# Hybrid attention, retention and mLSTM layer with routed experts

A Trainium2 kernel in Tile, and a series of changes to it. Each change is traced through the code, then its result is given.

The kernel projects 512 tokens into an attention, a retention and an mLSTM branch, merges the three under sigmoid gates, normalizes the result and sends it through 32 experts with top-4 routing. Most projection weights arrive by DMA in 2048-column pages and are split into high and low parts, and each product with them is accumulated from three matmul terms in PSUM. The pages `fp` and `rp` are fixed SBUF buffers that successive phases reuse through views, while the PSUM pools `acc` and `mxp` hold four one-bank tiles each and `sm` holds short-lived SBUF tiles. The four heads of `retention` and of `mlstm` are handled by Python loops that unroll at build time. Semaphore waits are derived from the order in which the code issues accesses to the same bytes, so the reader of a page gets what the last earlier line wrote there.

## The inputs

The reference program's inputs, by name, type and shape:

~~~text
x: float32 [1, 512, 1024]
w_in: float32 [1, 1024, 8712]
ret_gn: float32 [1, 512]
ml_conv_w: float32 [1, 4, 512]
ml_conv_b: float32 [1, 512]
ml_wq: float32 [1, 128, 4, 4]
ml_wk: float32 [1, 128, 4, 4]
ml_wv: float32 [1, 128, 4, 4]
ml_bi: float32 [1, 4]
ml_bf: float32 [1, 4]
ml_gn: float32 [1, 512]
ml_skip: float32 [1, 512]
w_branch: float32 [1, 3, 512, 1024]
w_out: float32 [1, 1024, 1024]
ln1_g: float32 [1, 1024]
ln1_b: float32 [1, 1024]
w_router: float32 [1, 1024, 32]
b_router: float32 [1, 32]
w_gate: float32 [1, 32, 1024, 1024]
b_gate: float32 [1, 32, 1024]
w_up: float32 [1, 32, 1024, 1024]
b_up: float32 [1, 32, 1024]
w_down: float32 [1, 32, 1024, 1024]
b_down: float32 [1, 32, 1024]
ln2_g: float32 [1, 1024]
ln2_b: float32 [1, 1024]
~~~

## The kernel

This version passes the check below. Parts that the changes do not touch are left out, as marked.

~~~python
import math
from contextlib import ExitStack
import concourse.bass as bass
import concourse.tile as tile
from concourse import mybir
from concourse.bass import ds
from concourse._compat import with_exitstack
F32 = mybir.dt.float32
F32R = mybir.dt.float32r
BF = mybir.dt.bfloat16
I32 = mybir.dt.int32
U32 = mybir.dt.uint32
AF = mybir.ActivationFunctionType
OP = mybir.AluOpType
AX = mybir.AxisListType
S = 512
D = 1024
E = 32
FF = 1024
NT = S // 128
EPS = 1e-5
ALPHA = 2.0 ** 0.25
LIM = 7.0
SALPHA = 1.702
SIGLIM = 1.0 / (1.0 + math.exp(-LIM * SALPHA))
CUTS = (512, 512, 704, 1024, 1024)
CUT = 5
NORM2 = (), (0, 1), (2, 3)
PAGE, NF, NR = 2048, 12, 8
C = 96
NB = 24
@with_exitstack
def hybrid_layer(ctx: ExitStack, tc: tile.TileContext, A, out, dbg=None):
    nc = tc.nc
    V, SC, PE, PO = nc.vector, nc.scalar, nc.tensor, nc.gpsimd
    cst = ctx.enter_context(tc.tile_pool(name="cst", bufs=1))
    sm = ctx.enter_context(tc.tile_pool(name="sm", bufs=2))
    acc = ctx.enter_context(tc.tile_pool(name="acc", bufs=4, space=bass.MemoryType.PSUM))
    mxp = ctx.enter_context(tc.tile_pool(name="mxp", bufs=4, space=bass.MemoryType.PSUM))
    dram = ctx.enter_context(tc.tile_pool(name="dram", bufs=1, space=bass.MemoryType.DRAM))
    fp = [cst.tile([128, PAGE], F32, tag=f"f{i}", name=f"f{i}") for i in range(NF)]
    rp = [cst.tile([128, PAGE], F32R, tag=f"r{i}", name=f"r{i}") for i in range(NR)]
    xes = ExitStack()
    xpool = xes.enter_context(tc.tile_pool(name="xpool", bufs=1, reuse_waits="tile"))
    xp = [xpool.tile([128, PAGE], F32R, name=f"x{i}") for i in range(4)]
    def v3(t, a, n=PAGE):
        return t[:, 0:n].rearrange("p (a b) -> p a b", a=a)
    def ps(name):
        return mxp.tile([128, 512], F32, tag="mx", name=name)
    def pa(name):
        return acc.tile([128, 512], F32, tag="acc", name=name)
    def t512(name):
        return sm.tile([128, 512], F32, tag="t512", name=name, bufs=3)
    uid = [0]
    raws = [fp[0], fp[1]]
    HALF = PAGE // 2
# ... lines 57 to 60 left out
    def next_page():
        raws.append(raws.pop(0))
        return raws[-1]
    def load(src, a, n=PAGE):
        t = v3(next_page(), a, n)
        nc.sync.dma_start(t, src)
        return t
    def split_to(hi, lo, src):
        a = SC.activation(hi, src, AF.Copy)
        last_split[:] = [a.ins, V.tensor_tensor(lo, src, hi.bitcast(F32), op=OP.subtract).ins]
    def split(raw, a, n=PAGE):
        got = []
        for i in range(2):
            hi, lo = (v3(t[nspl[0] % len(t)], a // 2, n // 2) for t in (his, los))
            nspl[0] += 1
            split_to(hi, lo, raw[:, i * (a // 2):(i + 1) * (a // 2)])
            got.append((hi, lo))
        return got
    def mm3(po, lh, ll, rh, rl, ks, first=True, last=True):
        n = 0
        for l, r in ((lh, rh), (lh, rl), (ll, rh)):
            for k in ks:
                PE.matmul(po, l(k), r(k), start=first and n == 0, stop=last and n == 3 * len(ks) - 1)
                n += 1
    ident = cst.tile([128, 128], F32, name="ident")
    pcol = cst.tile([128, 32], F32, name="pcol")
    hb = cst.tile([4, 2], F32, name="hb")
    mhalf = cst.tile([128, 4], F32, name="mhalf")
# ... lines 89 to 93 left out
    def first_w(i):
        s = slice(4 * i, 4 * i + 4)
        nc.sync.dma_start(wraw[:, s], A["w_aq"][0][:, s])
    def first_x(k, n):
        nc.sync.dma_start(xraw[k // 4][:, k % 4:k % 4 + n], A["xT"][:, k:k + n, :])
    XP = ((0, 1), (1, 1), (2, 2), (4, 2), (6, 2))
# ... lines 100 to 113 left out
    def xh(k, s=slice(0, 512)):
        return xhi[k // 4][:, k % 4, s]
    def xl(k, s=slice(0, 512)):
        return xlo[k // 4][:, k % 4, s]
    def blk(b):
        return slice(128 * b, 128 * b + 128)
    def mm_cols(p, w, s):
        for i, (hi, lo) in enumerate(w):
            mm3(p, lambda k: hi[:, k - 4 * i, s], lambda k: lo[:, k - 4 * i, s], xh, xl, range(4 * i, 4 * i + 4),
                first=i == 0, last=i == 1)
    def gemm_cols(name, nt, evac, w0=None):
        for c in range(nt // 2):
            w = w0 if w0 and c == 0 else split(load(A[name][c], 8), 8)
            for j in range(2):
                p = pa(f"p_{name}_{c}_{j}")
                mm_cols(p, w, blk(j))
                evac(2 * c + j, p)
    def mm_rows(p, w, lh, ll, start=True, part=None, n=None):
        for i, (hi, lo) in enumerate(w):
            if part in (None, i):
                mm3(p, lh, ll, lambda k: hi[:, k - 2 * i, :], lambda k: lo[:, k - 2 * i, :], range(2 * i, 2 * i + 2),
                    first=start and i == 0, last=i == (n or len(w)) - 1)
    def gemm_rows(name, g, tok, evac):
        w = sum((split(load(A[name][2 * g + kh], 4), 4) for kh in range(2)), [])
        for tb in range(NT):
            p = pa(f"p_{name}_{g}_{tb}")
            s = tok(tb)
            mm_rows(p, w, lambda k: xh(k, s), lambda k: xl(k, s))
            evac(tb, p)
    aqk = [fp[2 + g].rearrange("p (h w t) -> p h w t", h=2, w=2) for g in range(3)]
    def evac_aqk(which):
        def f(t, p):
            g, hp = divmod(t, 2)
            o = aqk[g][:, hp, which, :]
            if g == 0:
                SC.activation(o, p, AF.Copy)
            else:
                SC.activation(o.rearrange("p (z l) -> p z l", z=4), p.rearrange("p (l z) -> p z l", z=4), AF.Copy)
        return f
# ... lines 153 to 159 left out
    UNITS = [(0, 0, 0, 128)] + [(0, n, 128 + 256 * (n - 1), 256) for n in (1, 2, 3)]
# ... lines 161 to 163 left out
    def att_scores(h):
        hp, hh = divmod(h, 2)
        if hh == 0:
            nmx[hp] = sm.tile([128, 3, 4, 2], F32, tag="nmx", name=f"nmx{hp}")
            sums[hp] = sm.tile([128, 3, 4, 2], F32, tag="sums", name=f"sums{hp}")
# ... lines 169 to 171 left out
        q0, k0 = aqk[0][r, hp, 0, :], aqk[0][r, hp, 1, :]
        pA = ps(f"sA{h}")
        PE.matmul(pA[:, 0:128], q0[:, 0:128], k0[:, 0:128], start=True, stop=True)
        PE.matmul(pA[:, 128:384], q0[:, 128:256], k0[:, 0:256], start=True, stop=True)
        pB = ps(f"sB{h}")
        for n in (2, 3):
            PE.matmul(pB[:, 256 * (n - 2):256 * (n - 1)], q0[:, blk(n)], k0[:, 128 * n - 128:128 * n + 128],
# ... lines 179 to 183 left out
        for g in (1, 2):
            p = ps(f"sz{g}_{h}")
            q, k = aqk[g][r, hp, 0, :], aqk[g][r, hp, 1, :]
            for u in range(4):
# ... lines 188 to 199 left out
    def att_weights(hp):
        mx = nmx[hp]
        lse = sm.tile([128, 3, 4, 2], F32, tag="lse", name=f"lse{hp}")
# ... lines 203 to 206 left out
        for g in range(3):
            p = ps(f"lr{g}_{hp}")
            for u in range(4):
                PE.transpose(p[0:2, blk(u) if g == 0 else slice(u, 512, 4)], lse[:, g, u, :], ident)
            V.tensor_copy(R[:, g, :], p[0:2, :])
        V.tensor_tensor(m, R[:, 0, :], R[:, 1, :], op=OP.max)
# ... lines 213 to 218 left out
        V.tensor_tensor(m, m, R[:, 1, :], op=OP.add)
        p = ps(f"lt{hp}")
        for u in range(4):
            PE.transpose(p[:, 2 * u:2 * u + 2], m[:, blk(u)], ident[0:2, 0:2])
            PE.transpose(p[:, 8 + 2 * u:10 + 2 * u], m[:, u:512:4], ident[0:2, 0:2])
        c = cc[hp] = sm.tile([128, 3, 4, 2], F32, tag="ac", name=f"ac{hp}")
        pt = p[:, 0:16].rearrange("p (g u h) -> p g u h", g=2, u=4)
        for g in range(3):
            V.tensor_tensor(c[:, g], mx[:, g], pt[:, min(g, 1)], op=OP.add)
        SC.activation(c, c, AF.Exp, scale=-1.0)
        for hh in range(2):
            e = ex[2 * hp + hh]
            for g, u, o, w in UNITS:
                V.tensor_scalar(e[:, o:o + w], e[:, o:o + w], c[:, g, u, hh:hh + 1], None, op0=OP.mult)
    av = [v3(fp[2 + g], 4) for g in range(3)]
    TODO = [(0, 0, 0, blk(0))]
    TODO += [(0, n - 1 + d, 128 + 256 * (n - 1) + 128 * d, blk(n)) for n in (1, 2, 3) for d in range(2)]
    TODO += [(g, u, 896 + 512 * (g - 1) + 128 * u, slice(u, 512, 4)) for g in (1, 2) for u in range(4)]
    def att_out(h, yh, yl):
        e = ex[h]
        py = ps(f"ay{h}")
        for q in range(0, 15, 4):
            part = TODO[q:q + 4]
            pt = ps(f"pt{h}_{q}")
            for i, (_, _, o, _) in enumerate(part):
                PE.transpose(pt[:, blk(i)], e[:, o:o + 128], ident)
            et = t512(f"et{h}_{q}")
            n = 128 * len(part)
            SC.activation(et[:, :n], pt[:, :n], AF.Copy)
            for i, (g, b, _, cols) in enumerate(part):
                PE.matmul(py[:, cols], av[g][:, b, blk(h)], et[:, blk(i)],
                          start=q + i == 0, stop=q + i == 14, skip_group_check=True)
        split_to(yh[:, h, :], yl[:, h, :], py)
    for h in range(4):
        att_scores(h)
    for hp in range(2):
        att_weights(hp)
    for g in range(3):
        tok = blk if g == 0 else (lambda u: slice(u, 512, 4))
        gemm_rows("w_av", g, tok, lambda tb, p, g=g: SC.activation(av[g][:, tb, :], p, AF.Copy))
    yr4 = [v3(rp[i], 4) for i in (0, 1, 2, 3)]
    for h in range(4):
        att_out(h, yr4[0], yr4[1])
    rqk = fp[5].rearrange("p (w h t) -> p w h t", w=2, h=2)
    gemm_cols("w_rq", 2, lambda t, p: SC.activation(rqk[:, 0, t, :], p, AF.Copy))
    gemm_cols("w_rk", 2, lambda t, p: SC.activation(rqk[:, 1, t, :], p, AF.Copy))
    rv = v3(fp[6], 4)
    gemm_rows("w_rv", 0, blk, lambda tb, p: SC.activation(rv[:, tb, :], p, AF.Copy))
    srg = v3(fp[8], 4)
    def evac_rg(t, p):
        SC.activation(srg[:, t, :], p, AF.Sigmoid)
        V.tensor_tensor(srg[:, t, :], srg[:, t, :], p, op=OP.mult)
    gemm_cols("w_rg", 4, evac_rg)
    dtab = v3(fp[2], 4)
    nc.sync.dma_start(dtab, A["dtab"])
    COL = [0, 512, 896, 1152, 1280]
    def stats(p, name):
        st = sm.tile([128, 4, 6], F32, tag="bst", name=f"bst{name}")
        mv_ = sm.tile([128, 4, 2], F32, tag="bmv", name=f"bmv{name}")
        for b in range(NT):
            V.bn_stats(st[:, b, :], p[b][:, 0:128])
            V.bn_aggr(mv_[:, b, :], st[:, b, :])
        return mv_
    def normed_T(p, mv_, rs, name):
        hn = t512(f"hn{name}")
        for b in range(NT):
            V.tensor_scalar(hn[:, blk(b)], p[b][:, 0:128], mv_[:, b, 0:1], rs[:, b:b + 1], op0=OP.subtract, op1=OP.mult)
        pT = ps(f"hT{name}")
        for b in range(NT):
            PE.transpose(pT[:, blk(b)], hn[:, blk(b)], ident)
        return pT
    def retention(h):
        hp, hh = divmod(h, 2)
        r = slice(64 * hh, 64 * hh + 64)
        sT = fp[3 + h % 2]
        for jb in range(NT):
            n = 512 - 128 * jb
            p = ps(f"rs{h}_{jb}")
            PE.matmul(p[:, :n], rqk[r, 1, hp, blk(jb)], rqk[r, 0, hp, 128 * jb:], start=True, stop=True)
            V.tensor_tensor(sT[:, COL[jb]:COL[jb] + n], p[:, :n], dtab[:, h, :n], op=OP.mult)
        p = ps(f"ro{h}")
        p = [p[:, blk(b)] for b in range(NT)]
        for ib in range(NT):
            for jb in range(ib + 1):
                o = COL[jb] + 128 * (ib - jb)
                PE.matmul(p[ib], sT[:, o:o + 128], rv[:, jb, blk(h)], start=jb == 0, stop=jb == ib)
        m2 = stats(p, f"r{h}")
        rs = sm.tile([128, 4], F32, tag="rs", name=f"rsr{h}")
        V.tensor_scalar(rs, m2[:, :, 1], EPS, None, op0=OP.add)
        PO.tensor_tensor(rs, rs, mhalf, op=OP.pow)
        pT = normed_T(p, m2, rs, f"r{h}")
        y = t512(f"yr{h}")
        V.scalar_tensor_tensor(y, pT, pcol[:, 20 + h:21 + h], srg[:, h, :], op0=OP.mult, op1=OP.mult)
        split_to(yr4[2][:, h, :], yr4[3][:, h, :], y)
    for h in range(4):
        retention(h)
    mx_ = v3(fp[11], 4)
    gemm_cols("w_mx", 4, lambda t, p: SC.activation(mx_[:, t, :], p, AF.Copy))
    wif = split(load(A["w_if"], 8, 512), 8, 512)
    pif = pa("pif")
    mm_cols(pif[0:64, :], wif, slice(0, 64))
    sgo = v3(fp[7], 4)
    gemm_cols("w_mo", 4, lambda t, p: SC.activation(sgo[:, t, :], p, AF.Sigmoid))
    rowA, rowB = v3(fp[9], 4)[0:4], v3(fp[10], 4)[0:4]
    fr, ab, lw, w1 = (rowA[:, i, :] for i in range(4))
    Frow, arow, z4, Mrow = (rowB[:, i, :] for i in (0, 1, 2, 3))
    V.memset(z4, 0.0)
    SC.activation(fr, pif[32:36, :], AF.Copy)
    SC.activation(ab, fr, AF.Abs, bias=hb[:, 1:2])
    SC.activation(ab, ab, AF.Exp, scale=-1.0)
    V.tensor_scalar(w1, ab, 1.0, None, op0=OP.add)
    SC.activation(lw, w1, AF.Ln)
    V.tensor_scalar(w1, w1, -1.0, None, op0=OP.add)
    V.tensor_tensor(lw, lw, ab, op=OP.mult)
    V.scalar_tensor_tensor(ab, w1, 0.0, ab, op0=OP.is_equal, op1=OP.mult)
    V.tensor_scalar(w1, w1, 1e-30, None, op0=OP.max)
    V.reciprocal(w1, w1)
    V.tensor_tensor(lw, lw, w1, op=OP.mult)
    V.tensor_tensor(lw, lw, ab, op=OP.add)
    V.tensor_scalar(fr, fr, hb[:, 1:2], 0.0, op0=OP.add, op1=OP.min)
    V.tensor_tensor(fr, fr, lw, op=OP.subtract)
    V.tensor_tensor_scan(Frow, fr, z4, 0.0, op0=OP.add, op1=OP.add)
    V.scalar_tensor_tensor(arow, pif[0:4, :], hb[:, 0:1], Frow, op0=OP.add, op1=OP.subtract)
    V.tensor_tensor_scan(Mrow, arow, z4, 0.0, op0=OP.max, op1=OP.max)
    V.tensor_tensor(Frow, Frow, Mrow, op=OP.add)
    SC.activation(Frow, Frow, AF.Exp, scale=-1.0)
    pcl = ps("pcl")
    for b in range(NT):
        PE.transpose(pcl[:, 4 * b:4 * b + 4], arow[:, blk(b)], ident[0:4, 0:4])
        PE.transpose(pcl[:, 16 + 4 * b:20 + 4 * b], Frow[:, blk(b)], ident[0:4, 0:4])
    acol = cst.tile([128, 2, NT, 4], F32, name="acol")
    V.tensor_copy(acol.rearrange("p a b c -> p (a b c)"), pcl[:, 0:32])
    mlw = fp[2][:, 0:1536].rearrange("p (w h d) -> p w h d", w=3, h=4)
    tri = fp[2][:, 1536:2048]
    nc.sync.dma_start(mlw, A["ml_w"])
    nc.sync.dma_start(tri, A["maskbig"])
    def mlstm(h):
        pack = fp[5 + h % 2]
        mq, mk = pack[:, 0:512], pack[:, 512:1024]
        mv = pack[:, 1024:1540].rearrange("p (b e) -> p b e", b=NT)
        mc = fp[10][:, 512 * (h % 2):512 * (h % 2) + 512]
        cw = lambda k: pcol[:, 4 * h + k:4 * h + k + 1]
        SC.activation(mc, mx_[:, h, :], AF.Identity, scale=cw(3), bias=pcol[:, 16 + h:17 + h])
        for k in (2, 1, 0):
            o = 3 - k
            V.scalar_tensor_tensor(mc[:, o:], mx_[:, h, 0:512 - o], cw(k), mc[:, o:], op0=OP.mult, op1=OP.add)
        SC.activation(mq, mc, AF.Sigmoid)
        V.tensor_tensor(mc, mc, mq, op=OP.mult)
        for i, o in ((0, mq), (1, mk)):
            p = ps(f"mqk{h}_{i}")
            PE.matmul(p, mlw[:, i, h, :], mc, start=True, stop=True)
            SC.activation(o, p, AF.Copy, scale=1.0 if i == 0 else 128.0 ** -0.5)
        p = ps(f"mv{h}")
        for tb in range(NT):
            PE.matmul(p[:, blk(tb)], mx_[:, h, blk(tb)], mlw[:, 2, h, :], start=True, stop=True)
        SC.activation(mv[:, :, 0:128], v3(p, NT, 512), AF.Copy)
        V.memset(mv[:, :, 128:129], 1.0)
        pM = ps(f"mM{h}")
        PE.matmul(pM, ident[0:4, h:h + 1].to_broadcast([4, 128]), Mrow, start=True, stop=True)
        w = fp[3][:, 0:1280]
        for sb in range(NT):
            n = 512 - 128 * sb
            V.scalar_tensor_tensor(w[:, COL[sb]:COL[sb] + n], pM[:, 128 * sb:], acol[:, 0, sb, h:h + 1], tri[:, :n],
                                   op0=OP.subtract, op1=OP.max)
        SC.activation(w, w, AF.Exp, scale=-1.0)
        for sb in range(NT):
            n = 512 - 128 * sb
            p = ps(f"ms{h}_{sb}")
            PE.matmul(p[:, :n], mk[:, blk(sb)], mq[:, 128 * sb:], start=True, stop=True)
            V.tensor_tensor(w[:, COL[sb]:COL[sb] + n], p[:, :n], w[:, COL[sb]:COL[sb] + n], op=OP.mult)
        po = [ps(f"mo{h}_{i}") for i in range(2)]
        p = [po[jb // 2][:, 256 * (jb % 2):256 * (jb % 2) + 256] for jb in range(NT)]
        for jb in range(NT):
            for sb in range(jb + 1):
                o = COL[sb] + 128 * (jb - sb)
                PE.matmul(p[jb][:, 0:129], w[:, o:o + 128], mv[:, sb, :], start=sb == 0, stop=sb == jb)
        m2 = stats(p, f"m{h}")
        rr = sm.tile([128, 4, 2], F32, tag="rr", name=f"rr{h}")
        for i in range(2):
            SC.activation(rr[:, 2 * i:2 * i + 2, 0], v3(po[i], 2, 512)[:, :, 128], AF.Abs)
        V.tensor_tensor(rr[:, :, 0], rr[:, :, 0], acol[:, 1, :, h], op=OP.max)
        V.reciprocal(rr[:, :, 0], rr[:, :, 0])
        V.tensor_tensor(rr[:, :, 1], rr[:, :, 0], rr[:, :, 0], op=OP.mult)
        V.tensor_tensor(rr[:, :, 1], rr[:, :, 1], m2[:, :, 1], op=OP.mult)
        rs = sm.tile([128, 4], F32, tag="rs", name=f"rsm{h}")
        V.tensor_scalar(rs, rr[:, :, 1], EPS, None, op0=OP.add)
        PO.tensor_tensor(rs, rs, mhalf, op=OP.pow)
        V.tensor_tensor(rs, rs, rr[:, :, 0], op=OP.mult)
        pT = normed_T(p, m2, rs, f"m{h}")
        SC.activation(mc, mc, AF.Copy, scale=pcol[:, 28 + h:29 + h])
        y = t512(f"ym{h}")
        V.scalar_tensor_tensor(y, pT, pcol[:, 24 + h:25 + h], mc, op0=OP.mult, op1=OP.add)
        V.tensor_tensor(sgo[:, h, :], y, sgo[:, h, :], op=OP.mult)
    for h in range(4):
        mlstm(h)
    mg = [v3(fp[i], 4) for i in (8, 9)]
    sg = v3(fp[4], 4)
    mgh = [v3(rp[i], 4) for i in (2, 0)]
    mgl = [v3(rp[i], 4) for i in (3, 1)]
    def branch(b, n, yh, yl):
        for half in range(2):
            for c in range(2):
                w = split(load(A["w_gates"][4 * b + 2 * half + c], 8), 8)
                for j in range(2):
                    p = pa(f"pg{b}_{half}_{c}_{j}")
                    mm_cols(p, w, blk(j))
                    SC.activation(sg[:, 2 * c + j, :], p, AF.Sigmoid)
            w = split(load(A["w_br"][2 * b + half], 4), 4)
            for d in range(4):
                p = pa(f"pb{b}_{half}_{d}")
                for i, (hi, lo) in enumerate(w):
                    mm3(p, lambda k: hi[:, k - 2 * i, blk(d)], lambda k: lo[:, k - 2 * i, blk(d)],
                        lambda k: yh[:, k, :], lambda k: yl[:, k, :], (2 * i, 2 * i + 1), first=i == 0, last=i == 1)
                o = mg[half][:, d, :]
                if n == 0:
                    V.tensor_tensor(o, p, sg[:, d, :], op=OP.mult)
                else:
                    V.tensor_tensor(sg[:, d, :], p, sg[:, d, :], op=OP.mult)
                    V.tensor_tensor(o, o, sg[:, d, :], op=OP.add)
                if n == 2 and half == 0:
                    split_to(mgh[0][:, d, :], mgl[0][:, d, :], o)
        if n == 2:
            for d in range(4):
                split_to(mgh[1][:, d, :], mgl[1][:, d, :], mg[1][:, d, :])
    branch(2, 0, yr4[0], yr4[1])
    branch(0, 1, yr4[2], yr4[3])
    for h in range(4):
        split_to(yr4[0][:, h, :], yr4[1][:, h, :], sgo[:, h, :])
    branch(1, 2, yr4[0], yr4[1])
    if dbg is not None and "mergedT" in dbg:
        for i in range(2):
            nc.sync.dma_start(dbg["mergedT"][i], mg[i])
    xes.close()
    gpool = ctx.enter_context(tc.tile_pool(name="gpool", bufs=1, reuse_waits="tile"))
    gp = [gpool.tile([128, PAGE], F32, name=f"g{i}") for i in range(3)]
    bhl = v3(gpool.tile([128, PAGE], F32R, name="bhl"), 2)
    for i in range(3):
        p0, j = (64, 0) if i == 2 else (0, i)
        for nh in range(2):
            c = slice(512 * nh, 512 * nh + 512)
            bb = t512(f"bb{i}{nh}")
            for o in (0, 32):
                nc.sync.dma_start(bb[p0 + o:p0 + o + 32], A["b_down"][:, c] if i == 2 else A["b_gu"][:, i, c])
            r = slice(p0, p0 + 64)
            if i == 1:
                V.tensor_scalar(bb[r], bb[r], 1.0, None, op0=OP.add)
            SC.activation(bhl[r, j, c], bb[r], AF.Copy)
            r = slice(p0 + 32, p0 + 64)
            V.tensor_tensor(bhl[r, j, c], bb[r], bhl[r, j, c].bitcast(F32), op=OP.subtract)
    x1d = dram.tile([S, D], F32, name="x1d")
    yb = dram.tile([S, D], F32, name="yb")
    ln1 = v3(fp[5], 2)
    zt = [v3(fp[i], 2) for i in (2, 3)]
    z = [zt[tb // 2][:, tb % 2, :] for tb in range(NT)]
    f6 = fp[6]
    wr, wrg = (v3(f6[:, 256 * i:256 * i + 256], 8, 256) for i in range(2))
    rc = f6[:, 512:1024]
    csb = v3(f6[:, 1536:1600], 2, 64)
    L0 = v3(f6[:, 1600:1728], NT, 128)
    lncol = v3(f6[:, 1728:1744], 2, 16)
    brt = f6[0:1, 1744:1776]
    iota_e, tokp = rc[:, 0:32], rc[:, 40:41]
    iota_s = cst.tile([128, 128], BF, name="iota_s")
    trib = cst.tile([128, 256], BF, name="trib")
    RH = cst.tile([128, NT, E, 5], BF, name="RH")
    selb = cst.tile([128, NT, E], BF, name="selb")
    qs = cst.tile([128, NT, E], F32, name="qs")
    num = cst.tile([128, 2], F32, name="num")
    lgx = cst.tile([128, NT, 36], F32, name="lgx")
    m4 = cst.tile([128, NT, 8], F32, name="m4")
    gi = cst.tile([C, E], I32, name="gi")
    gi1 = cst.tile([C, 1], I32, name="gi1")
    wi = cst.tile([C, E], F32, name="wi")
    BIG = 3.0e38
    def rows_bcast(t, name):
        for i, n in enumerate((name + "_g", name + "_b")):
            a = A[n]
            nc.sync.dma_start(t[:, i, :], bass.AP(tensor=a.tensor, offset=a.offset, ap=[[0, 128], [1, 1024]]))
    def ln_setup():
# ... lines 498 to 512 left out
        V.tensor_tensor(wrg, wr, lncol[:, 0, :, None].to_broadcast([128, 8, 32]), op=OP.mult)
        p = ps("csb")
        for k in range(8):
            PE.matmul(p[:, 0:32], rc[:, 320:448], wrg[:, k, :], start=k == 0, stop=k == 7)
# ... lines 517 to 520 left out
    def one_hot(e, name):
        o = sm.tile([128, NT, C], BF, tag="ohs", name=name)
        V.tensor_tensor(o, iota_s[:, None, 0:C].to_broadcast([128, NT, C]),
                        qs[:, :, e:e + 1].to_broadcast([128, NT, C]), op=OP.is_equal)
        return o
    def index_finish(p, n, m, g_out, w_out, name):
        t = sm.tile([128, 2, n], F32, tag=f"ixt{n}", name=name)[0:m]
        c = p[0:m, 0:5 * n].rearrange("p (e c) -> p c e", c=5)
        V.tensor_scalar(t[:, 0, :], c[:, 0, :], 0.0, 1e6, op0=OP.is_equal, op1=OP.mult)
        V.scalar_tensor_tensor(t[:, 1, :], c[:, 0, :], -1.0, t[:, 0, :], op0=OP.add, op1=OP.add)
        V.scalar_tensor_tensor(g_out, c[:, 1, :], 128.0, t[:, 1, :], op0=OP.mult, op1=OP.add)
        if w_out is not None:
            V.tensor_reduce(w_out, p[0:m, 0:5 * n].rearrange("p (e c) -> p e c", c=5)[:, :, 2:5], axis=AX.X, op=OP.add)
    def half_logits(tb, nh):
        zz = z[tb][:, 512 * nh:512 * nh + 512]
        p = ps(f"zT{tb}_{nh}")
        for k in range(4):
            PE.transpose(p[:, blk(k)], zz[:, blk(k)], ident)
        zT = t512(f"zTs{tb}_{nh}")
        SC.activation(zT, p, AF.Copy)
        p = ps(f"lg{tb}_{nh}")
        for k in range(4):
            PE.matmul(p[:, 0:32], zT[:, blk(k)], wrg[:, 4 * nh + k, :], start=k == 0, stop=k == 3)
        return p
    lst = {}
    def half_stats(zz, nh, name):
        if nh == 0:
            lst[name] = sm.tile([128, 2, 6], F32, tag="lst", name=f"lst{name}", bufs=4)
        n = zz.shape[0]
        V.bn_stats(lst[name][0:n, nh, :], zz[:, 512 * nh:512 * nh + 512])
    def norm_stats(name, n=128, eps=EPS):
        m = sm.tile([128, 4], F32, tag="lmv", name=f"lmv{name}", bufs=4)[0:n]
        V.bn_aggr(m[:, 0:2], lst.pop(name)[0:n].rearrange("p a b -> p (a b)"))
        V.tensor_scalar(m[:, 2:3], m[:, 1:2], eps, None, op0=OP.add)
        PO.tensor_tensor(m[:, 3:4], m[:, 2:3], mhalf[0:n, 0:1], op=OP.pow)
        return m
    def norm_apply(zz, m, gb, n=128, cut=512):
        a, b = slice(0, cut), slice(cut, 1024)
        V.scalar_tensor_tensor(zz[:, a], zz[:, a], m[:, 0:1], gb[0:n, 0, a], op0=OP.subtract, op1=OP.mult)
        if cut < 1024:
            V.scalar_tensor_tensor(m[:, 2:3], m[:, 0:1], -1.0, m[:, 3:4], op0=OP.mult, op1=OP.mult)
            SC.activation(zz[:, b], zz[:, b], AF.Identity, scale=m[:, 3:4], bias=m[:, 2:3])
            PO.tensor_tensor(zz[:, b], zz[:, b], gb[0:n, 0, b], op=OP.mult)
        V.scalar_tensor_tensor(zz[:, a], zz[:, a], m[:, 3:4], gb[0:n, 1, a], op0=OP.mult, op1=OP.add)
        if cut < 1024:
            PO.tensor_tensor(zz[:, b], zz[:, b], gb[0:n, 1, b], op=OP.add)
    sels, picks = {}, []
    oh0 = [f6[:, o:o + C] for o in (1776, 1776 + C, 576, 576 + C)]
    def route(tb, pl, m):
# ... lines 570 to 573 left out
        m8 = sm.tile([128, 8], F32, tag="m8", name=f"m8{tb}", bufs=4)
        V.max(m8, lg)
        V.tensor_copy(m4[:, tb, 0:4], m8[:, 0:4])
        lr = sm.tile([128, 36], F32, tag="lr", name=f"lr{tb}")
        V.match_replace(lr, in_to_replace=m4[:, tb, :], in_values=lgx[:, tb, :], imm_value=-BIG)
        sel = selb[:, tb, :]
        V.tensor_scalar(sel, lr[:, 0:32], -BIG, None, op0=OP.is_equal)
        p = ps(f"pos{tb}")
        for t in range(tb):
            PE.matmul(p[:, 0:E], trib[:, 128:256], selb[:, t, :], start=t == 0, stop=False)
# ... lines 584 to 587 left out
    def probs(tb):
        m8 = sels.pop(tb)
        sel = selb[:, tb, :]
        e4 = sm.tile([128, 4], F32, tag="e4", name=f"e4{tb}")
        P = sm.tile([128, E], F32, tag="P", name=f"P{tb}")
# ... lines 593 to 604 left out
    for nh in range(2):
        po = [pa(f"po{tb}") for tb in range(NT)] if nh == 0 else []
        w = []
        for kh in range(2):
            w += split(load(A["w_out"][2 * nh + kh], 4), 4)
            if nh == 0:
                for i in (2 * kh, 2 * kh + 1):
                    for tb in range(NT):
                        mm_rows(po[tb], w, mh(tb), ml(tb), part=i, n=4)
        for tb in range(NT):
            if nh == 0:
                p = po[tb]
            else:
                p = pa(f"po1_{tb}")
                mm_rows(p, w, mh(tb), ml(tb))
            o = z[tb][:, 512 * nh:512 * nh + 512]
# ... lines 621 to 623 left out
            if nh == 0:
                V.tensor_copy(L0[:, tb, :], pl[:, 0:32])
            else:
                m = norm_stats(f"a{tb}")
                route(tb, pl[:, 0:32], m)
                norm_apply(z[tb], m, ln1)
                nc.gpsimd.dma_start(x1d[blk(tb), :], z[tb])
                nc.gpsimd.dma_start(yb[blk(tb), :], z[tb])
    if dbg is not None and "x1" in dbg:
        nc.sync.dma_start(dbg["x1"], x1d)
    hgs = [v3(fp[7], 2)[:, 1, :], v3(fp[5], 2)[:, 0, :]]
# ... lines 635 to 637 left out
    DOWN = lambda e: [("w_down", e, nh, kh) for nh in range(2) for kh in range(2)]
    FB = NT + 2
    for e in range(E + 1):
        u = [(n, e, nh, kh) for nh in range(2) for n in ("w_gate", "w_up") for kh in range(2)] if e < E else []
        d = DOWN(e - 1) if e else []
        order += d + u if e in (FB, E - 1) else u + d
    loaded = {}
    some = [fp[0], fp[1]] + gp + [fp[i] for i in (8, 9, 4, 10)]
    late = [cst.tile([128, PAGE], F32, tag=f"r{i}", name=f"l{i}") for i in (1, 2, 3)]
    raws[:] = [fp[0], fp[7], fp[11]] + some[1:5] + late[:1] + some[5:] + late[1:]
    def fetch(n):
        for _ in range(n):
            if order:
                k = order.pop(0)
                loaded[k] = load(A[k[0]][k[1], k[2], k[3]], 4)
    def chunk_of(e):
        def f(n, nh, kh):
            k = (n, e, nh, kh)
            if k not in loaded:
                fetch(1)
            w = loaded.pop(k)
            return w if isinstance(w, list) else split(w, 4)
        return f
    fetch(len(raws))
    raws[:] = some + late[2:]
    def transposed(src, name, page, m=C):
        hl_ = page[:, 0:16 * m].rearrange("p (w a b) -> p w a b", w=2, a=8)
        for i in range(2):
            p = ps(f"t{name}_{i}")
            for k in range(4):
                PE.transpose(p[:, m * k:m * k + m], src[0:m, blk(4 * i + k)], ident[0:m, 0:m])
            s = slice(4 * i, 4 * i + 4)
            split_to(hl_[:, 0, s, :], hl_[:, 1, s, :], v3(p, 4, 4 * m))
        return hl_[:, 0], hl_[:, 1]
    x0 = rp[0][:, 0:16 * C].rearrange("p (w a b) -> p w a b", w=2, a=8)
    for i in range(2):
        p = pa(f"tx0_{i}")
        for tb in range(NT):
            for k in range(4):
# ... lines 677 to 685 left out
    selr = cst.tile([128, 33], F32R, name="selr")
# ... lines 687 to 690 left out
    def gather(dst, idx, src=x1d):
        nc.gpsimd.indirect_dma_start(out=dst, out_offset=None, in_=src,
                                     in_offset=bass.IndirectOffsetOnAxis(ap=idx, axis=0),
                                     bounds_check=S - 1, oob_is_err=False)
    def scatter(src, idx):
        nc.gpsimd.indirect_dma_start(out=yb, out_offset=bass.IndirectOffsetOnAxis(ap=idx, axis=0),
                                     in_=src, in_offset=None, bounds_check=S - 1, oob_is_err=False, compute_op=OP.add)
    def gate_up(name, chunk, selc, xT, h, m=C, between=None):
        xh_, xl_ = xT
        for nh in range(2):
# ... lines 701 to 703 left out
            for i, n in ((0, "w_gate"), (1, "w_up")):
                p = pa(f"gu{name}_{nh}_{i}")[0:m]
                w = sum((chunk(n, nh, kh) for kh in range(2)), [])
                mm_rows(p, w, lambda k: xh_[:, k, :], lambda k: xl_[:, k, :], n=len(w) + 1)
# ... lines 708 to 715 left out
            V.scalar_tensor_tensor(o, sgm, SIGLIM, o, op0=OP.min, op1=OP.mult)
    def down_half(name, chunk, hT, evac, selc, nh, m=C):
        p = pa(f"dn{name}_{nh}")[0:m]
        w = sum((chunk("w_down", nh, kh) for kh in range(2)), [])
        mm_rows(p, w, lambda k: hT[0][:, k, :], lambda k: hT[1][:, k, :], n=len(w) + 1)
        PE.matmul(p, selc[64:128].to_broadcast([64, m]), bhl[64:128, 0, 512 * nh:512 * nh + 512], start=False, stop=True)
        evac(nh, p)
    def down(*args):
        for nh in range(2):
            down_half(*args[:5], nh, *args[5:])
    def scaled_to(y, wcol):
        return lambda nh, p: SC.activation(y[:, 512 * nh:512 * nh + 512], p, AF.Copy, scale=wcol)
    def indices(e0, n):
        p = ps(f"ix{e0}")
        for e in range(e0, e0 + n):
            j = 5 * (e - e0)
            o = one_hot(e, f"oh{e}")
            for tb in range(NT):
                PE.matmul(p[0:C, j:j + 5], o[:, tb], RH[:, tb, e, :], start=tb == 0, stop=tb == NT - 1)
        index_finish(p, n, C, gi[:, e0:e0 + n], wi[:, e0:e0 + n], f"ixf{e0}")
    L = E - 1
    rows = fp[6][0:C, 0:1024]
    def down_and_add(e):
        yg = ygs[e % 2][0:C]
        down(str(e), chunk_of(e), hT.pop(e), scaled_to(yg, wi[:, e:e + 1]), selr[:, e:e + 1])
        scatter(yg, gi[:, e:e + 1])
    cnt = cst.tile([NB, 4, E], F32, name="cnt")
    novi = cst.tile([NB, 1], I32, name="novi")
    def count_blocks():
        p = ps("cnt")
        for tb in range(NT):
            PE.matmul(p[0:NB, 0:E], trib[:, 128:128 + NB], selb[:, tb, :], start=tb == 0, stop=tb == NT - 1)
        V.tensor_scalar(cnt[:, 0, :], p[0:NB, 0:E], float(C), None, op0=OP.is_gt)
        for n in range(C + 128, S, 128):
            V.scalar_tensor_tensor(cnt[:, 0, :], p[0:NB, 0:E], float(n), cnt[:, 0, :], op0=OP.is_gt, op1=OP.add)
        V.tensor_tensor_scan(cnt[:, 1, :], cnt[:, 0, :], cnt[:, 0, :], 0.0, op0=OP.add, op1=OP.bypass)
        V.tensor_copy(novi, cnt[:, 1, E - 1:E])
    def further_blocks():
        nov = nc.values_load(novi[0:1, 0:1], min_val=0, max_val=NB - 1)
        jcol = cst.tile([NB, 4], F32, name="jcol")
        erow = cst.tile([1, NB], I32, name="erow")
        jrow = cst.tile([128, NB], F32, name="jrow")
        qe = cst.tile([128, NT, 1], F32, name="qe")
        je = cst.tile([128, 1], F32, name="je")
        re = cst.tile([128, NT, 1, 5], BF, name="re")
        gio = cst.tile([128, 1], I32, name="gio")
        wio = cst.tile([128, 1], F32, name="wio")
        with tc.If(nov > 0):
# ... lines 764 to 769 left out
            V.tensor_scalar(jcol[:, 2:3], jcol[:, 2:3], 128.0, float(C - 128), op0=OP.mult, op1=OP.add)
            p = ps("ove")
            PE.transpose(p[0:1, 0:NB], jcol[:, 0:1], ident[0:NB, 0:NB])
            V.tensor_copy(erow, p[0:1, 0:NB])
            p = ps("ovj")
            PE.matmul(p[:, 0:NB], jcol[:, 2:3].to_broadcast([NB, 128]), ident[0:NB, 0:NB], start=True, stop=True)
            V.tensor_copy(jrow, p[:, 0:NB])
            main_raws = list(raws)
            raws[:] = raws[-1:]
            with tc.For_i(0, nov) as b:
# ... lines 780 to 783 left out
                V.tensor_copy(selr[:, 32:33], selr[:, ds(ev, 1)].bitcast(F32))
                p = ps("ovx")
                for tb in range(NT):
                    o = sm.tile([128, NT, C], BF, tag="ohs", name=f"ovo{tb}").rearrange("p t c -> p (t c)")[:, 0:128]
# ... lines 788 to 794 left out
                def chunk(n, nh, kh):
                    return split(load(A[n][ds(ev, 1), nh, kh].rearrange("e p k f -> p (e k) f"), 4), 4)
# ... lines 797 to 801 left out
    IB = 4
    p = ps("ix1")
    o = one_hot(1, "ohf")
    for tb in range(NT):
        PE.matmul(p[0:C, 0:2], o[:, tb], RH[:, tb, 1, 0:2], start=tb == 0, stop=tb == NT - 1)
    index_finish(p, 1, C, gi1, None, "ixf1")
    gather(xgs[1], gi1)
    hT = {}
    def turned_h(e):
        if e < 2:
            rp[1 + e] = cst.tile([128, PAGE], F32R, tag=f"r{1 + e}", name=f"h{e}")
        hT[e] = transposed(hgs[e % 2], f"hT{e}", rp[1 + e % 2])
    def first_indices():
        turned_h(0)
        for tb in range(NT):
            probs(tb)
        indices(0, IB)
        for e in (0, 1):
            gather(xgs[e % 2], gi[:, e + 2:e + 3])
    for e in range(E):
        if e == 1:
            for i, t in ((2, his), (3, los)):
                r = cst.tile([128, PAGE], F32R, tag=f"f{i}", name=f"s{i}")
# ... lines 825 to 833 left out
        if e == L:
# ... lines 835 to 838 left out
            gather(rows, gi[:, L:L + 1], yb)
        gate_up(str(e), chunk_of(e), selr[:, e:e + 1], xT.pop(e), hgs[e % 2], between=first_indices if e == 1 else None)
        if e == 0:
            PO.memset(xgs[0], 0.0)
# ... lines 843 to 858 left out
    def last_rows(nh, p):
        o = rows[:, 512 * nh:512 * nh + 512]
        V.scalar_tensor_tensor(o, p, wi[:, L:L + 1], o, op0=OP.mult, op1=OP.add)
        half_stats(rows, nh, "l")
    stores = []
    def norm2(blocks, after):
        with ExitStack() as es:
            for i in after:
                es.enter_context(tc.issue_after(i))
            for tb in blocks:
                for nh in range(2):
                    half_stats(z[tb], nh, f"b{tb}")
                m = norm_stats(f"b{tb}", eps=EPS / ALPHA ** 2)
                norm_apply(z[tb], m, ln2, cut=CUTS[tb])
                stores.append(nc.sync.dma_start(out[blk(tb), :], z[tb]))
    h = hT.pop(L)
    after_h = list(last_split)
    n2 = NORM2
    norm2(n2[0], after_h)
    w = []
    for i in range(4):
        with ExitStack() as es:
            for t in after_h if i else ():
                es.enter_context(tc.issue_after(t))
            w.append(split(loaded.pop(("w_down", L, i // 2, i % 2)), 4))
# ... lines 884 to 893 left out
    for t in stores:
        tc.add_manual_dep(d.ins, t.ins.name, mybir.DependencyInfo(mybir.DependencyClass.Sync, mybir.DependencyReason.DATA),
                          reason="after the rows' first values")
def layout(inputs):
# ... lines 898 to 903 left out
    cuts = np.cumsum((0,) + sizes)
    names = ("rq", "rk", "rv", "rg", "mx", "mi", "mf", "mo", "aq", "ak", "av", "gates")
    part = {n: w[:, cuts[i]:cuts[i + 1]] for i, n in enumerate(names)}
    def cols(a):
        n = a.shape[1] // 256
        return a.reshape(8, 128, n, 256).transpose(2, 1, 0, 3)
    def rows(a):
        n = a.shape[1] // 512
        kh = a.shape[0] // 512
        return a.reshape(kh, 4, 128, n, 512).transpose(3, 0, 2, 1, 4).reshape(n * kh, 128, 4, 512)
    o["xT"] = x.T.reshape(8, 128, 512).transpose(1, 0, 2)
    for n in ("rq", "rk", "rg", "mx", "mo", "aq", "ak", "gates"):
        o["w_" + n] = cols(part[n])
    for n in ("rv", "av"):
# ... lines 918 to 980 left out
def kernel(**inputs):
    import numpy as np
    import concourse.bacc as bacc
    from concourse.bass_utils import run_bass_kernel_spmd
    arrays = {f"in_{k}_dram": v for k, v in layout(inputs).items()}
    nc = bacc.Bacc("TRN2", target_bir_lowering=False, num_devices=1)
    A = {}
    for k, a in arrays.items():
        A[k[3:-5]] = nc.dram_tensor(k, a.shape, mybir.dt.from_np(a.dtype), kind="ExternalInput").ap()
    out = nc.dram_tensor("out_0_dram", (S, D), F32, kind="ExternalOutput").ap()
# ... lines 991 to 995 left out
~~~

## The check

Each version is built for the chip and then run in the instruction-level simulator with its race detector on. The run must end, and the outputs must be finite and agree with the reference within bounds. A version can fail by a data race (a PSUM bank conflict among them), a semaphore race, a deadlock, NaN or inf, wrong values, a read of memory that it has not written, or a refusal by the build. The simulator fills memory that was never written with NaN and refuses most reads of bytes that still belong to an earlier tile. Tile gives a tile its slot at its first write; tiles of one tag take their slots in the order in which the code first writes them, while other ready work may be reordered; a deadlock over slots is found when the kernel is built.

## Change 1, to the kernel above

This one passes the check and is taken as given; a later change starts from it.

~~~diff
--- before.py
+++ after.py
@@ -287,6 +287,13 @@
         for b in range(NT):
             PE.transpose(pT[:, blk(b)], hn[:, blk(b)], ident)
         return pT
+    def staggered(f):
+        todo = []
+        for h in range(8):
+            todo += [f(h)] if h < 4 else []
+            for g in list(reversed(todo)):
+                if next(g, todo) is todo:
+                    todo.remove(g)
     def retention(h):
         hp, hh = divmod(h, 2)
         r = slice(64 * hh, 64 * hh + 64)
~~~

## Change 2, on top of change 1

~~~diff
--- before.py
+++ after.py
@@ -283,7 +283,8 @@
         hn = t512(f"hn{name}")
         for b in range(NT):
             V.tensor_scalar(hn[:, blk(b)], p[b][:, 0:128], mv_[:, b, 0:1], rs[:, b:b + 1], op0=OP.subtract, op1=OP.mult)
-        pT = ps(f"hT{name}")
+        yield
+        pT = pa(f"hT{name}")
         for b in range(NT):
             PE.transpose(pT[:, blk(b)], hn[:, blk(b)], ident)
         return pT
@@ -291,7 +292,7 @@
         todo = []
         for h in range(8):
             todo += [f(h)] if h < 4 else []
-            for g in list(reversed(todo)):
+            for g in list(todo):
                 if next(g, todo) is todo:
                     todo.remove(g)
     def retention(h):
@@ -303,7 +304,8 @@
             p = ps(f"rs{h}_{jb}")
             PE.matmul(p[:, :n], rqk[r, 1, hp, blk(jb)], rqk[r, 0, hp, 128 * jb:], start=True, stop=True)
             V.tensor_tensor(sT[:, COL[jb]:COL[jb] + n], p[:, :n], dtab[:, h, :n], op=OP.mult)
-        p = ps(f"ro{h}")
+        yield
+        p = pa(f"ro{h}")
         p = [p[:, blk(b)] for b in range(NT)]
         for ib in range(NT):
             for jb in range(ib + 1):
@@ -313,12 +315,11 @@
         rs = sm.tile([128, 4], F32, tag="rs", name=f"rsr{h}")
         V.tensor_scalar(rs, m2[:, :, 1], EPS, None, op0=OP.add)
         PO.tensor_tensor(rs, rs, mhalf, op=OP.pow)
-        pT = normed_T(p, m2, rs, f"r{h}")
+        pT = yield from normed_T(p, m2, rs, f"r{h}")
         y = t512(f"yr{h}")
         V.scalar_tensor_tensor(y, pT, pcol[:, 20 + h:21 + h], srg[:, h, :], op0=OP.mult, op1=OP.mult)
         split_to(yr4[2][:, h, :], yr4[3][:, h, :], y)
-    for h in range(4):
-        retention(h)
+    staggered(retention)
     mx_ = v3(fp[11], 4)
     gemm_cols("w_mx", 4, lambda t, p: SC.activation(mx_[:, t, :], p, AF.Copy))
     wif = split(load(A["w_if"], 8, 512), 8, 512)
@@ -411,13 +412,12 @@
         V.tensor_scalar(rs, rr[:, :, 1], EPS, None, op0=OP.add)
         PO.tensor_tensor(rs, rs, mhalf, op=OP.pow)
         V.tensor_tensor(rs, rs, rr[:, :, 0], op=OP.mult)
-        pT = normed_T(p, m2, rs, f"m{h}")
+        pT = yield from normed_T(p, m2, rs, f"m{h}")
         SC.activation(mc, mc, AF.Copy, scale=pcol[:, 28 + h:29 + h])
         y = t512(f"ym{h}")
         V.scalar_tensor_tensor(y, pT, pcol[:, 24 + h:25 + h], mc, op0=OP.mult, op1=OP.add)
         V.tensor_tensor(sgo[:, h, :], y, sgo[:, h, :], op=OP.mult)
-    for h in range(4):
-        mlstm(h)
+    staggered(mlstm)
     mg = [v3(fp[i], 4) for i in (8, 9)]
     sg = v3(fp[4], 4)
     mgh = [v3(rp[i], 4) for i in (2, 0)]
~~~

The change turns `normed_T`, `retention` and `mlstm` into generators, moves the `hT` and `ro` tiles to `acc`, and drives the heads through `staggered`, now oldest first. Two things are to be checked: whether each head's `sT` page in `fp[3 + h % 2]` is read before a later head writes it, and whether every `acc` and `t512` slot is released before the interleaved order needs it again.

`retention` now has three steps: scores into `sT`; the `ro` matmuls, statistics and `hn`; the transposes, `y` and `split_to`. One head starts per round, and `for g in list(todo):` runs the oldest first. Head 0 reads `fp[3]` in round 1 and head 2 writes it in round 2; head 1 reads `fp[4]` in round 2 and head 3 writes it in round 3. Waits follow that issue order, so each page is read first. Head 3 ends in round 5 of 0 to 7, and `yield from` takes `pT` from the generator's `return pT`.

`ro` is last read by the `hn` line above the yield, and `hT` by `y` in the step that writes it. No `acc` tile crosses a yield, so four slots suffice. `t512` has `bufs=3`, and only `hn` crosses a yield. Its first writes alternate `hn`, `y`; the fourth, head 1's `y`, comes in round 3, after head 0's `hn` was transposed in round 2.

`mlstm` yields once, past its last read of `fp[3]`. Head 0 finishes with its `mc` half in round 1, and head 2 writes that half in round 2.

Verdict: it passes the check.

Result: the version passed the check.

## Change 3, on top of change 2

~~~diff
--- before.py
+++ after.py
@@ -292,7 +292,7 @@
         todo = []
         for h in range(8):
             todo += [f(h)] if h < 4 else []
-            for g in list(todo):
+            for g in list(reversed(todo)):
                 if next(g, todo) is todo:
                     todo.remove(g)
     def retention(h):
@@ -394,7 +394,8 @@
             p = ps(f"ms{h}_{sb}")
             PE.matmul(p[:, :n], mk[:, blk(sb)], mq[:, 128 * sb:], start=True, stop=True)
             V.tensor_tensor(w[:, COL[sb]:COL[sb] + n], p[:, :n], w[:, COL[sb]:COL[sb] + n], op=OP.mult)
-        po = [ps(f"mo{h}_{i}") for i in range(2)]
+        yield
+        po = [pa(f"mo{h}_{i}") for i in range(2)]
         p = [po[jb // 2][:, 256 * (jb % 2):256 * (jb % 2) + 256] for jb in range(NT)]
         for jb in range(NT):
             for sb in range(jb + 1):
~~~

The change makes `staggered` advance the newest head first, adds a yield in `mlstm` before the `mo` matmuls, and takes the `mo` tiles from `acc`. Two things are to be checked: whether each head's matmuls read `w` in `fp[3]` before the next head writes that page, and whether `mc` in `fp[10]` is last read before the head two later writes the same half.

`mlstm` now has three steps: products into `w`; the `mo` matmuls up to `hn`; the transposes, `mc`, `y` and `sgo`. The page of `w` is `fp[3][:, 0:1280]` for every head. Round 0 runs head 0's first step. In round 1 `for g in list(reversed(todo)):` takes head 1 before head 0, so head 1 fills all 1280 columns, and only then does head 0 issue `PE.matmul(p[jb][:, 0:129], w[:, o:o + 128], mv[:, sb, :], ...)`. Waits follow issue order, so this is no race: head 0 multiplies its own `mv` by head 1's weights. Heads 1 and 2 likewise get the weights of heads 2 and 3; only head 3 keeps its own.

`mc` uses half `h % 2` of the first 1024 columns of `fp[10]`. In round 2 head 2's first step rewrites half 0, and head 0's third step, last in that round, then scales and adds head 2's `mc`. This second fault comes a round after the first.

All the bytes are initialized and finite, so the wrong products run through the normalization into `sgo`, the merge and the output.

Verdict: it gives wrong values.

Result: the version gave wrong values.

~~~text
output 0 (1, 512, 1024): relative error 1.136e+00 (under 2e-2 is asked for); farthest at (0, 377, 624): 536.1871948242188 for -576.2041015625
~~~

## Change 4, on top of change 2

~~~diff
--- before.py
+++ after.py
@@ -394,7 +394,8 @@
             p = ps(f"ms{h}_{sb}")
             PE.matmul(p[:, :n], mk[:, blk(sb)], mq[:, 128 * sb:], start=True, stop=True)
             V.tensor_tensor(w[:, COL[sb]:COL[sb] + n], p[:, :n], w[:, COL[sb]:COL[sb] + n], op=OP.mult)
-        po = [ps(f"mo{h}_{i}") for i in range(2)]
+        yield
+        po = [pa(f"mo{h}_{i}") for i in range(2)]
         p = [po[jb // 2][:, 256 * (jb % 2):256 * (jb % 2) + 256] for jb in range(NT)]
         for jb in range(NT):
             for sb in range(jb + 1):
~~~

The change adds a yield in `mlstm` between the products into `w` and the `mo` matmuls, and takes the two `mo` tiles from `acc` instead of `mxp`. Two things are to be checked: whether each head's matmuls read `w` in `fp[3]` before the next head writes that page, and whether `mc` in `fp[10]` is last read before the head two later writes the same half.

`w` is `fp[3][:, 0:1280]` for every head, and the new yield lies between its products and the `mo` matmuls. `for g in list(todo):` advances the oldest head first. Round 1 therefore runs head 0's second step, where the matmuls read `w`, and then head 1's first step, which rewrites it. Rounds 2 and 3 do the same for heads 1 and 2. Waits follow this issue order, so each head multiplies its own weights. `mv` lies in `fp[5 + h % 2]`; head 0 reads it in round 1, and head 2 writes that page in round 2.

`mc` uses half `h % 2` of the first 1024 columns of `fp[10]`. Head 0's third step, with the scaling of `mc` and the sum `y`, opens round 2, and head 2's first step closes it. Head 1's opens round 3 ahead of head 3's. Each half is read last before it is rewritten.

The two `mo` tiles are last read by the `hn` line in the step that writes them, and `hT` lives within one step, so at most two of the four `acc` slots are held. Head 3 ends in round 5 of 0 to 7.

Verdict: it passes the check.

Result: the version passed the check.

## Change 5, on top of change 2

~~~diff
--- before.py
+++ after.py
@@ -283,8 +283,7 @@
         hn = t512(f"hn{name}")
         for b in range(NT):
             V.tensor_scalar(hn[:, blk(b)], p[b][:, 0:128], mv_[:, b, 0:1], rs[:, b:b + 1], op0=OP.subtract, op1=OP.mult)
-        yield
-        pT = pa(f"hT{name}")
+        pT = ps(f"hT{name}")
         for b in range(NT):
             PE.transpose(pT[:, blk(b)], hn[:, blk(b)], ident)
         return pT
@@ -394,7 +393,8 @@
             p = ps(f"ms{h}_{sb}")
             PE.matmul(p[:, :n], mk[:, blk(sb)], mq[:, 128 * sb:], start=True, stop=True)
             V.tensor_tensor(w[:, COL[sb]:COL[sb] + n], p[:, :n], w[:, COL[sb]:COL[sb] + n], op=OP.mult)
-        po = [ps(f"mo{h}_{i}") for i in range(2)]
+        yield
+        po = [pa(f"mo{h}_{i}") for i in range(2)]
         p = [po[jb // 2][:, 256 * (jb % 2):256 * (jb % 2) + 256] for jb in range(NT)]
         for jb in range(NT):
             for sb in range(jb + 1):
~~~

The change removes the yield from `normed_T`, returns its `hT` tile to `mxp`, adds a yield in `mlstm` before the `mo` matmuls, and takes the `mo` tiles from `acc`. Two things are to be checked: whether each head's matmuls read `w` in `fp[3]` before the next head writes that page, and whether `yield from normed_T(...)` in both callers still delivers the `hT` tile as `pT`.

`w` is `fp[3][:, 0:1280]` for every head. `for g in list(todo):` runs head 0's `mo` matmuls in round 1 before head 1's first step rewrites the page, and the later rounds repeat this for the next pair. That place holds.

`normed_T` has lost its only `yield`, so it is an ordinary function and its call returns the `mxp` tile of 128 by 512. `pT = yield from normed_T(...)` now iterates over that tile, yielding `pT[0]`, `pT[1]` and onward along 128 partitions. Head 0 gets eight `next` calls: one for the scores, then seven that each hand back a row. Heads 1 to 3 get six, five and four rows. No row `is todo`, so no head is removed, and after round 7 all four stand suspended in that line.

Hence `split_to(yr4[2][:, h, :], yr4[3][:, h, :], y)` is never issued. `mlstm` stalls the same way and leaves `sgo` a bare sigmoid, but `sgo` is initialized and is used only after `branch(0, 1, yr4[2], yr4[3])`. That branch's first `w_br` product in `mm3` reads `yh[:, k, :]` at `k` = 0, in `rp[2]`, where no head was stored.

Verdict: it reads memory that it has not written, or goes out of bounds.

Result: the version read memory that it had not written, or went out of bounds.

~~~text
RuntimeError: Attempt to read data for sbuf tensor r2_83 (id: 20) accessed memory that's uninitialized
~~~
